# A change to a kernel

A Trainium2 kernel in raw Bass. Each change is traced through the code before it is run; then its result is given, and at the end why.

## The inputs

From the reference program:

~~~python
D_MODEL = 1024
BATCH = 1
SEQ = 512
DEPTH = 2
SSM_GROUP = 16
N_GROUPS = D_MODEL // SSM_GROUP
SSM_STATE = 64
N_HEADS = 16
HEAD_DIM = D_MODEL // N_HEADS
ATTN_DIM = N_HEADS * HEAD_DIM
D_FF = 4 * D_MODEL
Q_BLOCK = 128
N_A_LAYERS = DEPTH // 2
N_B_LAYERS = DEPTH - N_A_LAYERS
RMS_EPS = 1e-6
DT_MIN = 1e-3
DT_MAX = 1e-1
DEPTH_2 = 1
MEM_LEN = 256
DIFF_HEADS = 8
DIFF_HEAD_DIM = 64
DIFF_V_DIM = 2 * DIFF_HEAD_DIM
DIFF_QK_WIDTH = DIFF_HEADS * 2 * DIFF_HEAD_DIM
DIFF_WIDTH = DIFF_HEADS * DIFF_V_DIM
CONV_WIDTH = D_MODEL
CONV_K = 3
MEM_HEADS = 4
MEM_HEAD_DIM = 256
MEM_WIDTH = MEM_HEADS * MEM_HEAD_DIM
N_BRANCH = 3
D_FF_2 = 4 * D_MODEL
NORM_EPS = 1e-6
MASK_VALUE = -1e30
SPLIT_SIZES = (DIFF_QK_WIDTH, DIFF_QK_WIDTH, DIFF_WIDTH, 3 * CONV_WIDTH, MEM_WIDTH, N_BRANCH * D_MODEL)
SPLIT_POINTS = tuple(int(v) for v in np.cumsum(SPLIT_SIZES)[:-1])
PROJ_WIDTH = int(sum(SPLIT_SIZES))
_drawn_inputs = setup_inputs
def setup_inputs(seed=0):
    out = dict(first_inputs(seed))
    for name, value in second_inputs(seed + 1).items():
        if name != "x":
            out[name + "_2"] = value
    return out
def setup_inputs(seed=0):
    import zlib
    import numpy as np
    out = dict(_drawn_inputs(seed))
    spreads = {}
    factors = {'ssm_a_re': 64.0,
     'norm_mem_g_2': 8.0,
     'q_norm_g_2': 6.577,
     'k_norm_g_2': 6.163,
     'lam_k1_2': 2.997,
     'lam_q2_2': 24.141,
     'lam_k2_2': 64.0,
     'subln_g_2': 11.855,
     'mq_norm_g_2': 8.0,
     'mk_norm_g_2': 8.0,
     'norm_mlp_g_2': 3.802}
    for name, (base, spread) in spreads.items():
        noise = np.random.default_rng([zlib.crc32(name.encode()), seed]).standard_normal(out[name].shape)
        drawn = base * np.exp(spread * noise) if base else spread * noise
        out[name] = __import__('jax').numpy.asarray(drawn.astype(out[name].dtype))
    for name, factor in factors.items():
        out[name] = (out[name] * factor).astype(out[name].dtype)
    return out
~~~

## The kernel

This version passes the check below. Parts that the changes do not touch are left out, as marked.

~~~python
import math
from contextlib import ExitStack
import numpy as np
import concourse.bass as bass
from concourse import mybir
F32 = mybir.dt.float32
F32R = mybir.dt.float32r
ACT = mybir.ActivationFunctionType
ALU = mybir.AluOpType
AX = mybir.AxisListType
P = 128
D = 1024
L = 512
KC = D // P
# ... lines 15 to 17 left out
EPS = 1e-6
# ... lines 19 to 29 left out
HD = 64
# ... lines 31 to 34 left out
STAGES = [("glu", 16)]
# ... lines 36 to 43 left out
FIRST, COUNT, NSLAB = {}, dict(STAGES), 0
for _n, _c in STAGES:
    FIRST[_n] = NSLAB
# ... lines 47 to 51 left out
PERS = [D, 256, 128]
LAM_INIT = 0.8 - 0.6 * math.exp(-0.3 * 0)
class Slab:
    def __init__(self, at, idx, it, body):
        self.at, self.idx, self.it, self.body = at, idx, it, body
    def done(self, d=0):
        n = self.at + d + 1
        return n if self.it is None else self.it * self.body + n
    def raw_full(self, d=0):
        n = 16 * ((self.at + d) // RAW + 1)
        return n if self.it is None else self.it * (16 * self.body // RAW) + n
    def chunk(self, per=1):
        n = self.idx // per
        return n if self.it is None else self.it * (self.body // per) + n
class Counts:
    def __init__(self):
        self.n, self.it, self.per = {}, None, {}
    def up(self, sem, by=1):
        self.n[sem] = self.n.get(sem, 0) + by
        return self.now(sem)
    def now(self, sem, d=0):
        n = self.n.get(sem, 0) + d
        return n if self.it is None or not self.per.get(sem) else self.it * self.per[sem] + n
def loop(eng, cnt, times, per):
    before = {s: cnt.n.get(s, 0) for s in per}
    with eng.Fori(0, times) as it:
        cnt.it, cnt.per = it, per
        yield it
        cnt.it, cnt.per = None, {}
# ... lines 81 to 83 left out
def slabs(eng, cnt, name, per, body=4, peel=0):
# ... lines 85 to 97 left out
def two_blocks(nc, a):
    ctx = ExitStack()
    base = 16512
    KB = 1024
    def at(name, off, shape, dt=F32):
        return nc.alloc_sbuf_tensor_at(name, [P] + list(shape), dt, offset=base + off)
    R = at("resid", 0, [KC, L])
# ... lines 105 to 108 left out
    P1, P2, P3, P4 = (64 + 32 * i for i in range(4))
    XH, XL = at("x_hi", P1 * KB, [KC, L], F32R), at("x_lo", (P1 + 16) * KB, [KC, L], F32R)
    AH, AL = at("a_hi", P2 * KB, [KC, L], F32R), at("a_lo", (P2 + 16) * KB, [KC, L], F32R)
    QH, QL = at("q_hi", P3 * KB, [KC, L], F32R), at("q_lo", (P3 + 16) * KB, [KC, L], F32R)
    KH, KL = at("k_hi", P4 * KB, [KC, L], F32R), at("k_lo", (P4 + 16) * KB, [KC, L], F32R)
    VH2, VL2 = at("v2_hi", P2 * KB, [TB, D], F32R), at("v2_lo", (P2 + 16) * KB, [TB, D], F32R)
    NE = TB * (TB + 1) // 2 * P
    FKH, FKL = at("fox_kh", P4 * KB, [2, L], F32R), at("fox_kl", (P4 + 4) * KB, [2, L], F32R)
    FVH, FVL = at("fox_vh", (P4 + 8) * KB, [2, TB, P], F32R), at("fox_vl", (P4 + 12) * KB, [2, TB, P], F32R)
    F_E = at("fox_e", (P4 + 16) * KB, [NE])
    F_PH, F_PL = at("fox_ph", (P4 + 21) * KB, [NE], F32R), at("fox_pl", (P4 + 26) * KB, [NE], F32R)
    FQ, FK = at("fox_fq", 48 * KB, [HEADS // 4, L], F32R), at("fox_fk", 56 * KB, [HEADS // 4, L], F32R)
    FNH, FNL = at("f_nh", (P3 + 8) * KB, [L], F32R), at("f_nl", (P3 + 10) * KB, [L], F32R)
    FPH, FPL = at("f_ph", (P3 + 12) * KB, [L], F32R), at("f_pl", (P3 + 14) * KB, [L], F32R)
    FZ, FS, FT, ONES16 = (at(n, (P3 + 24 + 2 * i) * KB, [L]) for i, n in enumerate(("f_z", "f_s", "f_t", "f_one")))
# ... lines 124 to 130 stand in the diff
    M_PH, M_PL = at("mem_ph", (P2 + 16) * KB, [MB, L], F32R), at("mem_pl", (P2 + 20) * KB, [MB, L], F32R)
    MKH, MKL = at("mk_hi", P4 * KB, [KC, ML], F32R), at("mk_lo", (P4 + 8) * KB, [KC, ML], F32R)
    MVH, MVL = at("mv_hi", (P4 + 16) * KB, [MB, D], F32R), at("mv_lo", (P4 + 24) * KB, [MB, D], F32R)
    so = 48 * KB
    def ss(name, nbytes, shape, dt=F32):
        nonlocal so
# ... lines 137 to 163 left out
    def sm(name, shape, dt=F32):
        nonlocal so
        n = int(np.prod(shape)) * 4
        n += -n % 32
        so += n
        assert so <= lim, (name, so, lim)
        return at(name, so - n, shape, dt)
    RB = sm("rms", [L])
    T, T2, SQ, ACC, PSQ = (sm(n, [L]) for n in ("t", "t2", "sq", "acc", "psq"))
    VAL = at("val", (P2 + 28) * KB, [L])
    ident = sm("ident", [P])
    onesd = sm("ones", [P])
    bo64 = sm("ones64", [P])
    bo16 = PSQ[:, 0:P]
    maskr, identr = sm("mask_r", [P], F32R), sm("ident_r", [P], F32R)
# ... lines 179 to 187 stand in the diff
    SA = {}
    for tile, names in ((T2, "logdt are aim gain skip dt er zr"), (SQ, "th ph sin cos n den fr fi"),
                        (ACC, "t0 t1 wr wi s1 s2 s3 num"), (T, "var root rms w_si_r w_si_i")):
        for i, n in enumerate(names.split()):
            SA[n] = tile[:, i * G:(i + 1) * G]
    def pb(name):
        return ctx.enter_context(nc.psum_tensor(name, [P, 512], F32))
    with ctx:
# ... lines 196 to 199 left out
        TR = [pb("tr0"), pb("tr1"), pb("tr2")]
        AUX = TR[2]
        MS = [SC[qb // 2][:, qb % 2 * ML:(qb % 2 + 1) * ML] for qb in range(TB)]
        MO = (SC[2], TR[2])
        def sem(name):
            return ctx.enter_context(nc.semaphore(name))
        s_raw = [sem(f"raw_full{i}") for i in range(RAW)]
        s_hi, s_lo = sem("w_hi_done"), sem("w_lo_done")
        s_used, s_evac = sem("slab_used"), sem("slab_evac")
        s_x, s_hid = sem("x_ready"), sem("hid_ready")
        s_t, s_h = sem("t_ready"), sem("h_ready")
        s_step, s_astep, s_pstep = sem("dve_step"), sem("act_step"), sem("pool_step")
        s_in = [sem(f"in{i}") for i in range(7)]
        s_out = sem("out_written")
        s_ss, s_ms, s_v, s_rt = sem("sumsq_ready"), sem("meansq_ready"), sem("var_ready"), sem("root_ready")
        s_sig, s_sq, s_tp = sem("sig_ready"), sem("square_ready"), sem("transposed")
        s_const = sem("consts_ready")
        s_rows, s_frow = sem("f_rows"), [sem(f"f_ready{q}") for q in range(4)]
        s_sc, s_mx, s_e, s_p = sem("scores_done"), sem("max_ready"), sem("exp_ready"), sem("probs_ready")
        s_ph, s_pl, s_o, s_oh = sem("probs_hi"), sem("probs_lo"), sem("attn_out"), sem("attn_hi")
        s_tab, s_b0, s_dk, s_cl, s_wt, s_wtt, s_wi = (sem(n) for n in ("tables_ready", "b0_ready", "d_diag_ready", "cl_ready", "wt_ready", "wt_transposed", "wi_ready"))
        s_k, s_kp, s_vk, s_vr, s_yk, s_yr = (sem(n) for n in ("kernels_done", "kp_ready", "inflow_done", "inflow_read", "within_done", "within_read"))
        s_mt = [sem(f"mt_full{i}") for i in range(2)]
        s_u, s_usq, s_ug, s_usum = (sem(n) for n in ("u_ready", "u_squares", "u_gain", "u_sum"))
        s_state, s_y2, s_z = (sem(n) for n in ("states_ready", "y2_done", "z_ready"))
        s_zd, s_zb = ([sem(f"{n}{i}") for i in range(ZP)] for n in ("z_dram", "zb_full"))
# ... lines 226 to 232 stand in the diff
        def _(sp):
            def load(slot, slab, full):
                sp.dma_start(raw[:, slot, :], a["w"][bass.ds(slab, 1), :, :].rearrange("a p n -> (a p) n")).then_inc(full, 16)
            sp.wait_ge(s_in[0], 16)
            sp.dma_start(U[:], a["x_a"]).then_inc(s_in[6], 16)
            sp.wait_ge(s_in[5], 32)
# ... lines 239 to 252 left out
            for n in range(KC):
                sp.wait_ge(s_evac, NSLAB - KC + n + 1)
                sp.dma_start(a["out"][:, n, :], R[:, n, :]).then_inc(s_out, 16)
            sp.wait_ge(s_out, 16 * KC)
        @block.tensor
        def _(pe):
            c = Counts()
            def linear(sl, xh, xl, cols=L, mid=None, ready=None):
                b = (sl.at) % 2
                pe.wait_ge(s_lo, sl.done())
                if sl.at >= 2:
                    pe.wait_ge(s_evac, sl.done(-2))
                out = LIN[b][:, 0:cols]
                for k in range(KC):
                    if ready is not None:
                        pe.wait_ge(s_x, ready(k))
                    if k == 3 and mid is not None:
                        mid()
                    w = slice(k * P, (k + 1) * P)
                    nc.tensor.matmul(out, WH[:, b, w], xh[:, k, 0:cols], start=(k == 0), stop=False)
                    nc.tensor.matmul(out, WH[:, b, w], xl[:, k, 0:cols], start=False, stop=False)
                    last = nc.tensor.matmul(out, WL[:, b, w], xh[:, k, 0:cols], start=False, stop=(k == KC - 1))
                last.then_inc(s_used, 1)
            def mean_square(cols=L, wait=True):
                pe.wait_ge(s_ss, c.up(s_ss))
                nc.tensor.matmul(AUX[:, 0:cols], onesd[:], ACC[:, 0:cols], start=True, stop=True).then_inc(s_ms, 1)
# ... lines 279 to 313 left out
            pe.sem_inc(s_wtt, 1)
# ... lines 315 to 358 left out
            def mlp(name):
                ready = chunks()
                hid0 = c.now(s_hid)
                buf = [(AH, AL), (QH, QL)]
                for part in ("up0", "up1", "down0", "up2", "down1", "up3", "down2", "down3"):
                    q = int(part[-1])
                    if part[:-1] == "up":
                        stage(f"{name}.{part}", XH, XL, L, ready, True)
                        ready = None
                    else:
                        pe.wait_ge(s_hid, hid0 + KC * (q + 1))
                        stage(f"{name}.{part}", *buf[q % 2])
                c.up(s_hid, KC * QUARTERS)
            mlp("mlp1")
            def to_keys(name, xh, xl, cols=L, blocks=TB):
# ... lines 374 to 379 left out
                for sl in slabs(pe, c, name, {s_x: 4}, peel=1):
                    def mid():
# ... lines 382 to 386 left out
                pe.wait_ge(s_evac, FIRST[name] + COUNT[name])
# ... lines 388 to 415 left out
            def causal_values(out, vh, vl, ph, pl, cols):
                for kb in range(TB):
# ... lines 418 to 420 left out
                    dst = out[:, kb * P:L]
# ... lines 422 to 449 left out
            for pair in range(HEADS // 2):
# ... lines 451 to 460 left out
                if more:
                    linear(nxt[1], AH, AL)
                pe.wait_ge(s_x, x + (2 if more else 1))
                causal_transposes(F_E)
                if more:
                    linear(nxt[2], AH, AL)
                probs_out(pair)
                pe.wait_ge(s_e, c.up(s_e, TB))
                if more:
                    pe.wait_ge(s_x, x + 3)
                    fox_scores(2 * pair + 2)
                    pe.wait_ge(s_evac, nxt[2].done())
                    values_turn()
# ... lines 474 to 490 stand in the diff
            c.up(s_x, 2 * KC)
            to_keys("dif_v", XH, XL)
            pe.wait_ge(s_x, c.now(s_x))
            def dif_scores(h, comp):
                causal_scores(QH[:, h, :], QL[:, h, :], KH[:, h, :], KL[:, h, :], slice(HD * comp, HD * comp + HD), None)
# ... lines 496 to 498 left out
            for h in range(DH):
                for i in range(2):
                    linear(Slab(FIRST["conv"] + 3 * h + i, 3 * h + i, None, 0), XH, XL)
# ... lines 502 to 512 left out
                nc.tensor.matmul(AUX[:], onesd[:], SQ[:], start=True, stop=True).then_inc(s_ms, 1)
# ... lines 514 to 566 left out
            stage("merge_o", KH, KL, ready=chunks())
            mlp("mlp3")
        @block.scalar
        def _(act):
            c = Counts()
            def split_hi(sl):
                if sl.at + 2 >= NSLAB: return
                b, r = (sl.at + 2) % 2, (sl.at + 2) % RAW
                act.wait_ge(s_raw[r], sl.raw_full(2))
                if sl.at >= 0:
                    act.wait_ge(s_used, sl.done())
                nc.scalar.activation(WH[:, b, :], raw[:, r, :], ACT.Copy).then_inc(s_hi, 1)
            def f32(ap):
                return ap.bitcast(F32)
            def hi(dst, src, scale=1.0):
# ... lines 582 to 588 stand in the diff
            for dst, name in ((Cre, "c_re"), (Cim, "c_im")):
                act.dma_start(dst[:], a[name]).then_inc(s_in[4], 16)
            act.dma_start(VECT[:], a["vecs"]).then_inc(s_in[2], 16)
            act.dma_start(COLT[:], a["cols"]).then_inc(s_in[2], 16)
            act.wait_ge(s_in[0], 16)
            nc.scalar.activation(SA["dt"], SA["logdt"], ACT.Exp).then_inc(s_astep, 1)
            act.wait_ge(s_v, c.up(s_v))
            nc.scalar.activation(SA["er"], SA["zr"], ACT.Exp).then_inc(s_astep, 1)
            act.wait_ge(s_v, c.up(s_v))
            nc.scalar.activation(SA["sin"], SA["th"], ACT.Sin).then_inc(s_astep, 1)
            nc.scalar.activation(SA["cos"], SA["ph"], ACT.Sin).then_inc(s_astep, 1)
            act.wait_ge(s_in[6], 16)
            for h in range(2):
                g = slice(h * G // 2, (h + 1) * G // 2)
                nc.scalar.activation(Y[:, g, :], U[:, g, :], ACT.Square).then_inc(s_usq, 1)
# ... lines 604 to 632 left out
            def within_read(b):
                act.wait_ge(s_yk, c.up(s_yk))
                nc.scalar.activation(Y[:, bass.ds(b * GB, GB), :].rearrange("p g k -> p (g k)"), TR[2][:], ACT.Copy).then_inc(s_yr, 1)
# ... lines 636 to 643 left out
            act.dma_start(R[:], a["x_b"]).then_inc(s_in[1], 16)
# ... lines 645 to 657 left out
            for k in range(KC):
                if k % (KC // ZP) == 0:
                    act.wait_ge(s_zb[k // (KC // ZP)], 16)
                hi(QH[:, k, :], ZB[:, k, :])
            def row(t, n):
                return t[:, bass.ds(n, 1), :].rearrange("p a t -> p (a t)") if not isinstance(n, int) else t[:, n, :]
            def gain(name, n):
                v = vec[name]
                return v[:, bass.ds(n, 1)] if not isinstance(n, int) else v[:, n:n + 1]
            act.wait_ge(s_in[2], 32)
            for sl in slabs(act, c, "glu", {s_t: 2}, peel=1):
                split_hi(sl)
                if sl.idx % 2:
                    n = sl.chunk(2)
                    act.wait_ge(s_used, sl.done())
                    nc.scalar.activation(SQ[:].rearrange("p (k j) -> p j k", j=CH),
# ... lines 674 to 680 stand in the diff
                    q = int(part[-1])
                    up = part[:-1] == "up"
                    for sl in slabs(act, c, f"{name}.{part}", {s_t: 4} if up else {}):
                        split_hi(sl)
                        if up:
                            act.wait_ge(s_t, c.up(s_t))
# ... lines 687 to 694 stand in the diff
                    split_hi(sl)
                    act.wait_ge(s_tp, c.up(s_tp))
# ... lines 697 to 702 stand in the diff
                split_hi(sl)
                if j % 3 < 2:
                    act.wait_ge(s_evac, sl.done())
                    hi(dst, T[:])
            act.wait_ge(s_v, c.up(s_v))
            nc.scalar.activation(FT[hd, :], FS[hd, :], ACT.Exp, scale=-1.0).then_inc(s_rt, 1)
            fox_in(0, QH[:, 0, :])
            act.wait_ge(s_v, c.up(s_v))
            nc.scalar.activation(FT[hd, :], FT[hd, :], ACT.Ln).then_inc(s_rt, 1)
            fox_in(1, FKH[:, 0, :])
            act.wait_ge(s_rows, 2)
            def forget_rows(q):
                for r, (dst, src) in enumerate(((FQ, FPH), (FQ, FPL), (FK, FNH), (FK, FNL))):
                    act.dma_start(dst[32 * q + r:32 * q + r + 1, :, :].bitcast(F32), src[q:HEADS:4, :].bitcast(F32)).then_inc(s_frow[q], 16)
# ... lines 717 to 723 left out
            def causal_hi(dst):
                act.wait_ge(s_tp, c.up(s_tp))
                for bank, n in ((0, L), (1, L), (2, 2 * P)):
                    nc.scalar.activation(dst[:, bank * L:bank * L + n], TR[bank][:, 0:n], ACT.Copy).then_inc(s_ph, 1)
            def fox_out(par, ch):
                rows = slice(HD * par, HD * par + HD)
                act.wait_ge(s_o, c.up(s_o))
                nc.scalar.activation(row(QH[rows], ch), TR[0][rows, :], ACT.Copy).then_inc(s_oh, 1)
# ... lines 732 to 753 left out
                if more:
                    causal_exps(F_E)
                    fox_v_hi((pair + 1) % 2)
            def residual_hi(name, g):
                for sl in slabs(act, c, name, {}):
# ... lines 759 to 773 stand in the diff
                        act.wait_ge(s_t, c.up(s_t))
                        hi(dst[:, i, :], bufs[i % len(bufs)][:, 0:cols])
                for i in range(COUNT[name]):
                    sl = Slab(FIRST[name] + i, i, None, 0)
                    act.wait_ge(s_evac, sl.done())
# ... lines 779 to 792 stand in the diff
            def dif_out(n):
                act.wait_ge(s_t, c.up(s_t))
                hi(QH[:, n, :], T[:])
            causal_exps(D_E[0], 0)
            for h in range(DH):
                conv = [Slab(FIRST["conv"] + 3 * h + i, 3 * h + i, None, 0) for i in range(3)]
# ... lines 799 to 801 left out
                split_hi(conv[0])
                split_hi(conv[1])
# ... lines 804 to 807 left out
                act.wait_ge(s_t, c.up(s_t))
                hi(KH[:, h, :], CY[:, h, :])
                act.wait_ge(s_o, c.up(s_o))
                nc.scalar.activation(T[:], TR[0][:], ACT.Copy).then_inc(s_oh, 1)
                nc.scalar.activation(SQ[:], TR[0][:], ACT.Square).then_inc(s_sq, 1)
                root(ACC[:], AUX[:], 2 * HD)
            dif_out(DH - 1)
            def mixed(name, b):
                for sl in slabs(act, c, name, {s_mg: 2}):
                    split_hi(sl)
                    if sl.idx % 2 == 0:
                        act.wait_ge(s_evac, sl.done())
                        nc.scalar.activation(SQ[:], T[:], ACT.Sigmoid, bias=gain(b, sl.chunk(2))).then_inc(s_sig, 1)
                    else:
                        c.up(s_mg)
            act.wait_ge(s_evac, FIRST["conv"] + COUNT["conv"])
# ... lines 824 to 834 left out
            def mem_exps():
                for qb in range(TB):
                    if qb % 2 == 0:
                        act.wait_ge(s_mx, c.up(s_mx))
                    nc.scalar.activation(M_E[:, qb, :], MS[qb], ACT.Exp,
                                         bias=mx[:, 0, qb:qb + 1], accum_out=sums[:, 0, qb:qb + 1]).then_inc(s_e, 1)
            mem_exps()
            for h in range(MH):
                split_hi(Slab(FIRST["mem_g"] + 2 * h, 2 * h, None, 0))
                act.wait_ge(s_tp, c.up(s_tp))
                for kb in range(MB):
                    nc.scalar.activation(M_PH[:, kb, :], TR[kb][:], ACT.Copy).then_inc(s_ph, 1)
# ... lines 847 to 852 left out
            act.wait_ge(s_evac, FIRST["mem_g"] + COUNT["mem_g"])
            for n in range(KC):
                nc.scalar.activation(MG[n][:], MG[n][:], ACT.Sigmoid, bias=gain("bg2", n)).then_inc(s_sig, 1)
# ... lines 856 to 862 left out
        def _(dve):
            c = Counts()
            TT, STT, TS = nc.vector.tensor_tensor, nc.vector.scalar_tensor_tensor, nc.vector.tensor_scalar
            def after(ins):
                ins.then_inc(s_step, 1)
                dve.wait_ge(s_step, c.up(s_step))
            def f32(ap):
                return ap.bitcast(F32)
            def split_lo(sl):
                if sl.at + 2 >= NSLAB: return
                b, r = (sl.at + 2) % 2, (sl.at + 2) % RAW
                dve.wait_ge(s_hi, sl.done(2))
                TT(WL[:, b, :], raw[:, r, :], f32(WH[:, b, :]), ALU.subtract).then_inc(s_lo, 1)
            def lo(dst, src, h, ready, scale=1.0):
                dve.wait_ge(s_h, c.up(s_h))
                STT(out=dst, in0=src, scalar=scale, in1=f32(h), op0=ALU.mult, op1=ALU.subtract).then_inc(ready, 1)
                c.up(ready)
            def row(t, n):
                return t[:, bass.ds(n, 1), :].rearrange("p a t -> p (a t)") if not isinstance(n, int) else t[:, n, :]
            def gain(name, n):
                v = vec[name]
                return v[:, bass.ds(n, 1)] if not isinstance(n, int) else v[:, n:n + 1]
            def split_read():
                dve.wait_ge(s_x, c.now(s_x))
            def inv_root(y, ms, t, eps=EPS):
                dve.wait_ge(s_rt, c.up(s_rt))
                after(STT(out=t, in0=y, scalar=-0.5, in1=y, op0=ALU.mult, op1=ALU.mult))
                after(STT(out=t, in0=ms, scalar=eps, in1=t, op0=ALU.add, op1=ALU.mult))
                after(STT(out=y, in0=t, scalar=1.5, in1=y, op0=ALU.add, op1=ALU.mult))
            def inv_rms(y, ms, cols=L, per=D):
                inv_root(y, ms, T2[:, 0:cols], EPS * per / D)
            dve.wait_ge(s_in[0], 16)
            dve.wait_ge(s_astep, 1)
            TT(SA["zr"], SA["are"], SA["dt"], ALU.mult).then_inc(s_v, 1)
# ... lines 897 to 907 left out
            TS(SA["th"], SA["th"], PI, -PI, ALU.min, ALU.max).then_inc(s_v, 1)
# ... lines 909 to 933 left out
            dve.wait_ge(s_in[2], 32)
            dve.wait_ge(s_in[5], 32)
# ... lines 936 to 957 left out
            dve.sem_inc(s_tab, 1)
            dve.wait_ge(s_usum, 1)
            nc.vector.tensor_reduce(SA["var"], AUX[:].rearrange("p (g k) -> p k g", k=NK), axis=AX.X, op=ALU.add).then_inc(s_v, 1)
# ... lines 961 to 972 left out
            for it in loop(dve, c, BATCHES, {s_step: 2}):
# ... lines 974 to 981 left out
                TT(WT[:], WT[:], TW[:], ALU.add).then_inc(s_wt, 1)
# ... lines 983 to 1004 left out
            for h in range(2):
# ... lines 1006 to 1008 left out
                dve.sem_inc(s_state, 1)
            for b in range(BATCHES):
# ... lines 1011 to 1013 left out
                TT(ys, ys, SC[b % 2][:], ALU.add).then_inc(s_ysum, 1)
# ... lines 1015 to 1018 left out
            dve.wait_ge(s_in[1], 16)
            for sl in slabs(dve, c, "glu", {s_sig: 2, s_t: 2, s_h: 2, s_x: 2}, peel=1):
# ... lines 1021 to 1025 left out
                else:
# ... lines 1027 to 1029 left out
                    TT(T[:], VAL[:], SQ[:], ALU.mult).then_inc(s_evac, 1)
                    dve.wait_ge(s_evac, sl.done())
                    TT(row(R, n), row(R, n), T[:], ALU.add).then_inc(s_t, 1)
                    split_lo(sl)
                    dve.wait_ge(s_t, c.up(s_t))
                    lo(row(XL, n), row(R, n), row(XH, n), s_x, gain("mlp0", n))
            def mlp(name, next_gain):
                inv_rms(RB[:], AUX[:])
                hid = ((AH, AL), (QH, QL))
                for part in ("up0", "up1", "down0", "up2", "down1", "up3", "down2", "down3"):
                    q = int(part[-1])
                    up = part[:-1] == "up"
                    last = q == QUARTERS - 1
                    for sl in slabs(dve, c, f"{name}.{part}", {s_t: 4, s_h: 4, s_hid: 4} if up else {s_h: 4 * len(next_gain), s_x: 4 * len(next_gain)} if last else {}):
                        dve.wait_ge(s_used, sl.done())
                        n = sl.chunk()
                        if up:
                            TT(T[:], LIN[sl.at % 2][:], RB[:], ALU.mult).then_inc(s_evac, 1)
                            dve.wait_ge(s_evac, sl.done())
                            STT(out=T2[:], in0=T[:], scalar=0.0, in1=T[:], op0=ALU.max, op1=ALU.mult).then_inc(s_t, 1)
                            split_lo(sl)
                            dve.wait_ge(s_t, c.up(s_t))
                            h, l = hid[q % 2]
                            lo(row(l, n), T2[:], row(h, n), s_hid)
                        else:
                            dve.wait_ge(s_evac, sl.done(-1))
                            TT(row(R, n), row(R, n), LIN[sl.at % 2][:], ALU.add).then_inc(s_evac, 1)
                            split_lo(sl)
                            if last and next_gain:
                                dve.wait_ge(s_evac, sl.done())
                                for g, h, l in next_gain:
                                    lo(row(l, n), row(R, n), row(h, n), s_x, gain(g, n))
                dve.wait_ge(s_evac, FIRST[name + ".down3"] + KC)
            mlp("mlp1", (("mix1", XH, XL), ("kv", AH, AL)))
            def keys(name, rb, h, l, cols=L, blocks=TB):
                for sl in slabs(dve, c, name, {s_h: 4, s_x: 4}):
                    dve.wait_ge(s_used, sl.done())
                    TT((T, T2)[sl.idx % 2][:, 0:cols], LIN[sl.at % 2][:, 0:cols], rb, ALU.mult).then_inc(s_evac, 1)
# ... lines 1068 to 1083 left out
            TT(FZ[hd, :], LIN[f_slab.at % 2][hd, :], RB[hd, :], ALU.mult).then_inc(s_evac, 1)
# ... lines 1085 to 1087 left out
            STT(out=FS[hd, :], in0=FZ[hd, :], scalar=-1.0, in1=FZ[hd, :], op0=ALU.mult, op1=ALU.max).then_inc(s_v, 1)
            fox_in(0, HD ** -0.5, QH[:, 0, :], QL[:, 0, :])
            dve.wait_ge(s_rt, c.up(s_rt))
            TS(FT[hd, :], FT[hd, :], 1.0, None, ALU.add).then_inc(s_v, 1)
            nc.vector.memset(ONES16[hd, :], 1.0)
            dve.wait_ge(s_rt, c.up(s_rt))
# ... lines 1094 to 1099 left out
            TS(FPL[hd, :], f32(FNL[hd, :]), -1.0, None, ALU.mult).then_inc(s_rows, 1)
# ... lines 1101 to 1112 left out
            def fox_probs():
                dve.wait_ge(s_e, c.up(s_e, TB))
                after(nc.vector.reciprocal(rs[:, 0, :], sums[:, 0, :]))
                for qb in (q for bank in BANKS for q in bank):
                    e = F_E[:, E_OFF[qb]:E_OFF[qb] + (qb + 1) * P]
                    TS(e, e, rs[:, 0, qb:qb + 1], None, ALU.mult).then_inc(s_p, 1)
            def fox_out(par, ch):
                rows = slice(HD * par, HD * par + HD)
                dve.wait_ge(s_oh, c.up(s_oh))
                TT(row(QL[rows], ch), TR[0][rows, :], f32(row(QH[rows], ch)), ALU.subtract).then_inc(s_x, 1)
# ... lines 1123 to 1146 left out
                    fox_v_lo(n)
            def residual(name, g):
                for sl in slabs(dve, c, name, {s_h: 4, s_x: 4}):
                    n = sl.chunk()
                    dve.wait_ge(s_used, sl.done())
                    TT(row(R, n), row(R, n), LIN[sl.at % 2][:], ALU.add).then_inc(s_evac, 1)
# ... lines 1153 to 1168 stand in the diff
                r = nc.vector.tensor_reduce(lam2[:, i:i + 1], T[:, 0:HD], axis=AX.X, op=ALU.add)
# ... lines 1170 to 1184 stand in the diff
                        lo(l[:, i, :], bufs[i % len(bufs)][:, 0:cols], h[:, i, :], s_x)
                for i in range(COUNT[name]):
                    sl = Slab(FIRST[name] + i, i, None, 0)
                    dve.wait_ge(s_used, sl.done())
                    split_read()
# ... lines 1190 to 1196 stand in the diff
                    dve.wait_ge(s_evac, sl.done())
                    for j in range(group):
                        s = bufs[(i - group + 1 + j) % len(bufs)][:, 0:cols]
                        STT(out=s, in0=s, scalar=col[gs[j]], in1=ACC[:, 0:cols], op0=ALU.mult, op1=ALU.mult).then_inc(s_t, 1)
                        c.up(s_t)
                los(COUNT[name] - group)
            head_norm("dif_q", RB[:], ["qg"], QH, QL, (T, VAL))
            head_norm("dif_k", RB[:], ["kg"], KH, KL, (T, VAL))
            keys("dif_v", RB[:], VH2, VL2)
            def dif_probs():
                dve.wait_ge(s_e, c.up(s_e, 2 * TB))
                after(nc.vector.reciprocal(rs[:], sums[:]))
                after(TS(rs[:, 1, :], rs[:, 1, :], nlam[:], None, ALU.mult))
                for qb in (q for bank in BANKS for q in bank):
                    s = slice(E_OFF[qb], E_OFF[qb] + (qb + 1) * P)
                    after(TS(D_E[0][:, s], D_E[0][:, s], rs[:, 0, qb:qb + 1], None, ALU.mult))
                    STT(out=D_E[0][:, s], in0=D_E[1][:, s], scalar=rs[:, 1, qb:qb + 1], in1=D_E[0][:, s],
                        op0=ALU.mult, op1=ALU.add).then_inc(s_p, 1)
            def dif_norm():
                inv_rms(ACC[:], AUX[:], L, 2 * HD)
                dve.wait_ge(s_oh, c.up(s_oh))
                STT(out=T[:], in0=T[:], scalar=col["sub"], in1=ACC[:], op0=ALU.mult, op1=ALU.mult).then_inc(s_t, 1)
# ... lines 1219 to 1222 left out
            for h in range(DH):
# ... lines 1224 to 1230 left out
                TT(u, LIN[conv[0].at % 2][:], RB[:], ALU.mult).then_inc(s_evac, 1)
# ... lines 1232 to 1250 left out
                TT(y, y, RB[:], ALU.mult).then_inc(s_t, 1)
# ... lines 1252 to 1255 left out
            def mixed(name, first=False):
                per = {s_sig: 2, s_mg: 2}
                for sl in slabs(dve, c, name, per):
                    dve.wait_ge(s_used, sl.done())
                    if sl.idx % 2 == 0:
                        split_read()
                        TT(T[:], LIN[sl.at % 2][:], RB[:], ALU.mult).then_inc(s_evac, 1)
# ... lines 1263 to 1266 left out
                    if first:
                        TT(row(M, n), LIN[sl.at % 2][:], SQ[:], ALU.mult).then_inc(s_evac, 1)
                        split_lo(sl)
                        dve.sem_inc(s_mg, 1)
                        c.up(s_mg)
                        continue
                    TT(T2[:], LIN[sl.at % 2][:], SQ[:], ALU.mult).then_inc(s_evac, 1)
                    split_lo(sl)
                    dve.wait_ge(s_evac, sl.done())
                    TT(row(M, n), row(M, n), T2[:], ALU.add).then_inc(s_mg, 1)
# ... lines 1277 to 1292 left out
            def mem_gate(i):
                sl = Slab(FIRST["mem_g"] + i, i, None, 0)
                dve.wait_ge(s_used, sl.done())
                TT(MG[i][:], LIN[sl.at % 2][:], RB[:], ALU.mult).then_inc(s_evac, 1)
                split_lo(sl)
            mem_max()
            for h in range(MH):
                dve.wait_ge(s_e, c.up(s_e, TB))
                after(nc.vector.reciprocal(rs[:, 0, :], sums[:, 0, :]))
                for qb in range(TB):
                    TS(M_E[:, qb, :], M_E[:, qb, :], rs[:, 0, qb:qb + 1], None, ALU.mult).then_inc(s_p, 1)
# ... lines 1304 to 1311 left out
                for j in range(2):
                    dve.wait_ge(s_oh, c.up(s_oh))
                    TT(QL[:, 2 * h + j, :], MO[j][:], f32(QH[:, 2 * h + j, :]), ALU.subtract).then_inc(s_x, 1)
                    c.up(s_x)
            for n in range(KC):
                sl = Slab(FIRST["mem_o"] + n, n, None, 0)
                dve.wait_ge(s_used, sl.done())
                dve.wait_ge(s_sig, c.up(s_sig))
                if n:
                    dve.wait_ge(s_mg, c.now(s_mg))
                TT(T2[:], LIN[sl.at % 2][:], MG[n][:], ALU.mult).then_inc(s_evac, 1)
                split_lo(sl)
                dve.wait_ge(s_evac, sl.done())
# ... lines 1325 to 1330 stand in the diff
        def _(pool):
            c = Counts()
            g_ = nc.gpsimd
            def after(ins):
                ins.then_inc(s_pstep, 1)
                pool.wait_ge(s_pstep, c.up(s_pstep))
            after(g_.memset(onesd[:], 1.0 / D))
            for i, per in enumerate(PERS):
                after(g_.memset(epsc[:, i:i + 1], EPS * per / D))
            after(g_.memset(bo64[:], 0.0))
            after(g_.memset(bo16, 0.0))
            after(g_.memset(ident[:], 0.0))
            after(g_.memset(maskf, 0.0))
            after(g_.affine_select(out=ident[:], in_=ident[:], compare_op=ALU.not_equal, fill=1.0, base=0,
                                   pattern=[[-1, P]], channel_multiplier=1))
            after(g_.affine_select(out=maskf, in_=maskf, compare_op=ALU.is_ge, fill=-1e30, base=0,
                                   pattern=[[-1, P]], channel_multiplier=1))
            after(g_.tensor_copy(maskr[:], maskf))
            after(g_.tensor_copy(identr[:], ident[:]))
            for i in range(P // HD):
                after(g_.memset(bo64[i * HD:(i + 1) * HD, i * HD:(i + 1) * HD], 1.0 / HD))
            b16 = bo16.rearrange("p (b c) -> p b c", c=GC)
            after(g_.memset(bo16, 1.0 / D))
            after(g_.affine_select(out=b16, in_=b16, compare_op=ALU.is_ge, fill=0.0, base=0,
                                   pattern=[[-GC, CH], [0, GC]], channel_multiplier=1))
            after(g_.affine_select(out=b16, in_=b16, compare_op=ALU.is_ge, fill=0.0, base=GC - 1,
                                   pattern=[[GC, CH], [0, GC]], channel_multiplier=-1))
            pool.sem_inc(s_const, 1)
            pool.wait_ge(s_in[0], 16)
            pool.wait_ge(s_in[6], 16)
            g_.tensor_tensor(V[:], U[:], SA["gain"].unsqueeze(2).to_broadcast([P, G, NK]), ALU.mult).then_inc(s_ug, 1)
# ... lines 1362 to 1364 left out
            pool.wait_ge(s_in[4], 32)
            pool.wait_ge(s_tab, 1)
            for b in range(BATCHES):
# ... lines 1368 to 1375 left out
                g_.tensor_tensor(clb, clb, TC[:], ALU.add).then_inc(s_cl, 1)
            def square_sum(src, n, cols=L):
                if isinstance(n, int) and n == 0:
                    after(g_.tensor_tensor(ACC[:, 0:cols], src, src, ALU.mult))
                else:
                    after(g_.tensor_tensor(PSQ[:, 0:cols], src, src, ALU.mult))
                    after(g_.tensor_tensor(ACC[:, 0:cols], ACC[:, 0:cols], PSQ[:, 0:cols], ALU.add))
            for n in range(KC):
                pool.wait_ge(s_t, c.up(s_t))
                square_sum(R[:, n, :], n)
            pool.sem_inc(s_ss, 1)
            def residual_squares(stage):
                for n in range(KC):
                    pool.wait_ge(s_evac, FIRST[stage] + n + 1)
                    square_sum(R[:, n, :], n)
                pool.sem_inc(s_ss, 1)
            residual_squares("mlp1.down3")
            g_.memset(FQ[:].bitcast(F32), 1.0)
# ... lines 1394 to 1406 stand in the diff
            pool.sem_inc(s_ss, 1)
            residual_squares("merge_o")
TWO_PI = (6.28125, float(np.float32(0.0019350051879882812)), float(np.float32(2 * math.pi - 6.28125 - 0.0019350051879882812)))
def kernel(**inputs):
    import concourse.bacc as bacc
# ... lines 1412 to 1418 left out
    def mlp(w1, w2):
        up, down = cols(w1), [cols(w2[q * D:(q + 1) * D]) for q in range(QUARTERS)]
        ups = [up[q * KC:(q + 1) * KC] for q in range(QUARTERS)]
        return [ups[0], ups[1], down[0], ups[2], down[1], ups[3], down[2], down[3]]
# ... lines 1423 to 1440 left out
    vecs = dict(mlp0=x["mlp_norm"][0], mix1=x["mix_norm"][1], kv=x["kv_norm"], mlp1=x["mlp_norm"][1],
                final=x["final_norm"], mix_2=x["norm_mix_g_2"][0], memg=x["norm_mem_g_2"][0],
# ... lines 1443 to 1463 left out
    lamv = np.concatenate([x[n][0] for n in ("lam_q1_2", "lam_k1_2", "lam_q2_2", "lam_k2_2")])
    arrays = dict(
# ... lines 1466 to 1469 left out
        lamv=np.broadcast_to(lamv[None, :], (P, 4 * HD)),
# ... lines 1471 to 1478 left out
~~~

## The check

Each version is built for the chip and then run in the instruction-level simulator with its race detector on. The run must end, and the outputs must be finite and agree with the reference within bounds. A version can fail by a data race, a semaphore race, a deadlock, NaN or inf, wrong values, a read of memory that it has not written, or a refusal by the build. The simulator fills memory that was never written with NaN and refuses most reads of bytes that still belong to an earlier tile. The race detector takes semaphore waits and drains, with what follows from them, as order. Queue order serves between TensorE's matmuls and transposes, except in the row-tile case below; on another engine it does not order a compute instruction's write after an earlier compute instruction's read, whatever the distance. It also counts as data races, when nothing orders them, two engines on one PSUM bank and 32-partition quadrant, reads included; two matmuls from different row tiles of one tiling mode into one bank and quadrant; and two Pool instructions in which different Q7 cores both read or both write the same 16 partitions, the cores being counted from each operand's start partition. A wait on an engine's compute instruction covers its earlier compute instructions. Most reads of SBUF or PSUM bytes last written under another tensor's name are refused, padding included.

## Change 1, to the kernel above

~~~diff
--- before.py
+++ after.py
@@ -124,7 +124,7 @@
     D_E = [at(f"dif_e{i}", (48 + 5 * i) * KB, [NE]) for i in range(2)]
     D_PL, D_PH = at("dif_pl", 53 * KB, [NE], F32R), at("dif_ph", 58 * KB, [NE], F32R)
     CU, CY = at("conv_u", P4 * KB, [KC, L]), at("conv_y", (P4 + 16) * KB, [KC, L])
-    XQ = at("x_sq", P2 * KB, [KC, L])
+    XQ, XQG = at("x_sq", P2 * KB, [KC, L]), at("x_gain_sq", (P2 + 16) * KB, [KC, L])
     MX = at("mem_x", P2 * KB, [KC, ML])
     MXH, MXL = at("mem_xh", (P2 + 8) * KB, [KC, ML], F32R), at("mem_xl", (P2 + 16) * KB, [KC, ML], F32R)
     M_E = at("mem_e", (P2 + 8) * KB, [TB, ML])
@@ -179,9 +179,10 @@
     VECT, COLT = sm("vecs", [len(VECS), KC]), sm("cols", [len(COLS)])
     vec = {n: VECT[:, i, :] for i, n in enumerate(VECS)}
     col = {n: COLT[:, i:i + 1] for i, n in enumerate(COLS)}
-    lamv = at("lam_v", 62 * KB, [4 * HD])
+    lamv = at("lam_v", (P4 + 31) * KB, [4 * HD])
     mx, sums, rs = sm("mx", [2, TB]), sm("sums", [2, TB]), sm("rs", [2, TB])
-    lam2, nlam, epsc = sm("lam2", [2]), sm("nlam", [1]), sm("epsc", [len(PERS)])
+    lam2, nlam, epsc = sm("lam2", [2]), sm("nlam", [1]), sm("epsc", [len(PERS) + 1])
+    vec["final_mix"] = sm("final_mix", [KC])[:]
     MBUF = (T, VAL, at("val2", (P2 + 24) * KB, [L]), at("val3", (P2 + 30) * KB, [L]))
     MG = [at(f"mem_gate{i}", (P2 + off) * KB, [L]) for i, off in enumerate((0, 2, 4, 6, 12, 14, 24, 30))]
     MRB = at("mem_rms", (P2 + 26) * KB, [ML])
@@ -226,7 +227,8 @@
         s_mg = sem("merged_ready")
         s_ysum = sem("y_sum")
         s_memin = sem("mem_in")
-        s_xq = sem("x_squared")
+        s_xq, s_xsum, s_xcomb = sem("x_squared"), sem("x_sums_ready"), sem("x_sums_combined")
+        s_gfm, s_rnorm = sem("final_mix_ready"), sem("resid_normed")
         maskf = RB[:, 0:P]
         block = ctx.enter_context(nc.Block())
         @block.sync
@@ -474,17 +476,21 @@
             c.up(s_x, SPLITS * HEADS // 2)
             stage("fox_o", QH, QL, ready=lambda k: X0 + 3 + SPLITS * k + (4 if k < KC - 1 else 2))
             mlp("mlp2")
-            mean_square()
+            def final_mean_squares():
+                pe.wait_ge(s_xcomb, 1)
+                nc.tensor.matmul(AUX[:], onesd[:], SQ[:], start=True, stop=True).then_inc(s_ms, 1)
+                nc.tensor.matmul(TR[1][:], onesd[:], ACC[:], start=True, stop=True).then_inc(s_ms, 1)
             def head_norm(name, ones, xh, xl, cols=L, group=1, ready=None):
                 def means(i):
                     pe.wait_ge(s_sq, c.up(s_sq))
                     nc.tensor.matmul(AUX[:, 0:cols], ones[:], SQ[:, 0:cols],
                                      start=i % group == 0, stop=i % group == group - 1).then_inc(s_ms, 1)
                 for i in range(COUNT[name]):
-                    linear(Slab(FIRST[name] + i, i, None, 0), xh, xl, cols, (lambda: means(i - 1)) if i else None,
-                           None if i else ready)
-                    if i == 0 and ready is not None:
-                        mean_square()
+                    late = i == 1 and ready is not None
+                    mid = None if i == 0 else final_mean_squares if late else (lambda: means(i - 1))
+                    linear(Slab(FIRST[name] + i, i, None, 0), xh, xl, cols, mid, None if i else ready)
+                    if late:
+                        means(0)
                 means(COUNT[name] - 1)
             head_norm("dif_q", bo64, XH, XL, ready=chunks())
             head_norm("dif_k", bo64, XH, XL)
@@ -582,7 +588,8 @@
                 nc.scalar.activation(dst, src, ACT.Copy, scale=scale).then_inc(s_h, 1)
             def root(y, ms, per=D, ready=s_ms):
                 act.wait_ge(ready, c.up(ready))
-                nc.scalar.activation(y, ms, ACT.Abs_reciprocal_sqrt, bias=epsc[:, PERS.index(per):PERS.index(per) + 1]).then_inc(s_rt, 1)
+                i = PERS.index(per) if per else len(PERS)
+                nc.scalar.activation(y, ms, ACT.Abs_reciprocal_sqrt, bias=epsc[:, i:i + 1]).then_inc(s_rt, 1)
             act.dma_start(T2[:, 0:5 * G], a["ssm_s"]).then_inc(s_in[0], 16)
             for dst, name in ((Bre, "b_re"), (Bim, "b_im")):
                 act.dma_start(dst[:], a[name]).then_inc(s_in[5], 16)
@@ -674,7 +681,7 @@
                                          LIN[sl.at % 2][:].rearrange("p (j k) -> p j k", j=CH), ACT.Sigmoid).then_inc(s_sig, 1)
                     act.wait_ge(s_t, c.up(s_t))
                     hi(row(XH, n), row(R, n), gain("mlp0", n))
-            def mlp(name, next_gain):
+            def mlp(name, next_gain, squares=False):
                 root(RB[:], AUX[:])
                 buf = (AH, QH)
                 for part in ("up0", "up1", "down0", "up2", "down1", "up3", "down2", "down3"):
@@ -687,8 +694,12 @@
                             hi(row(buf[q % 2], sl.chunk()), T2[:])
                         elif q == QUARTERS - 1 and next_gain:
                             act.wait_ge(s_evac, sl.done())
+                            n = sl.chunk()
                             for g, dst in next_gain:
-                                hi(row(dst, sl.chunk()), row(R, sl.chunk()), gain(g, sl.chunk()))
+                                hi(row(dst, n), row(R, n), gain(g, n))
+                            if squares:
+                                nc.scalar.activation(row(XQ, n), row(R, n), ACT.Square).then_inc(s_xq, 1)
+                                nc.scalar.activation(row(XQG, n), row(R, n), ACT.Square, scale=gain("final", n)).then_inc(s_xq, 1)
             mlp("mlp1", (("mix1", XH), ("kv", AH)))
             def keys(name, dst, blocks=TB):
                 for sl in slabs(act, c, name, {s_tp: 4}):
@@ -697,6 +708,7 @@
                     hi(dst[:, 0:blocks, bass.ds(sl.chunk() * P, P)], TR[0][:, 0:blocks * P].rearrange("p (b d) -> p b d", b=blocks))
             root(RB[:], AUX[:])
             split_hi(Slab(FIRST["fox_f"], 0, None, 0))
+            act.dma_start(lamv[:], a["lamv"]).then_inc(s_in[3], 16)
             hd = slice(0, HEADS)
             def fox_in(j, dst):
                 sl = Slab(FIRST["fox_qkv"] + j, j, None, 0)
@@ -759,15 +771,14 @@
                     split_hi(sl)
                     act.wait_ge(s_evac, sl.done())
                     hi(row(XH, sl.chunk()), row(R, sl.chunk()), gain(g, sl.chunk()))
+            act.wait_ge(s_v, c.up(s_v))
+            nc.scalar.activation(lam2[:], lam2[:], ACT.Exp).then_inc(s_rt, 1)
             residual_hi("fox_o", "mlp1")
-            mlp("mlp2", ())
-            root(RB[:], AUX[:])
-            act.dma_start(lamv[:], a["lamv"]).then_inc(s_in[3], 16)
-            for n in range(KC):
-                act.wait_ge(s_t, c.up(s_t))
-                hi(XH[:, n, :], R[:, n, :], vec["mix_2"][:, n:n + 1])
-                nc.scalar.activation(XQ[:, n, :], R[:, n, :], ACT.Square).then_inc(s_xq, 1)
-            root(RB[:], AUX[:])
+            act.wait_ge(s_gfm, 1)
+            mlp("mlp2", (("final_mix", XH),), True)
+            split_hi(Slab(FIRST["dif_q"], 0, None, 0))
+            root(RB[:], AUX[:], None)
+            root(PSQ[:], TR[1][:])
             def head_norm(name, dst, bufs, cols=L, group=1, per=D):
                 def his(first):
                     for i in range(first, first + group):
@@ -779,14 +790,13 @@
                     nc.scalar.activation(SQ[:, 0:cols], bufs[i % len(bufs)][:, 0:cols], ACT.Square).then_inc(s_sq, 1)
                     if i and i % group == 0:
                         his(i - group)
-                    split_hi(sl)
+                    if sl.at != FIRST["dif_q"]:
+                        split_hi(sl)
                     if i % group == group - 1:
                         root(ACC[:, 0:cols], AUX[:, 0:cols], per)
                     else:
                         act.wait_ge(s_ms, c.up(s_ms))
                 his(COUNT[name] - group)
-            act.wait_ge(s_v, c.up(s_v))
-            nc.scalar.activation(lam2[:], lam2[:], ACT.Exp).then_inc(s_rt, 1)
             head_norm("dif_q", QH, (T, VAL))
             head_norm("dif_k", KH, (T, VAL))
             keys("dif_v", VH2)
@@ -1153,16 +1163,6 @@
                     split_lo(sl)
                     dve.wait_ge(s_evac, sl.done())
                     lo(row(XL, n), row(R, n), row(XH, n), s_x, gain(g, n))
-            residual("fox_o", "mlp1")
-            mlp("mlp2", ())
-            inv_rms(RB[:], AUX[:])
-            for n in range(KC + 1):
-                if n < KC:
-                    STT(out=R[:, n, :], in0=R[:, n, :], scalar=gain("final", n), in1=RB[:], op0=ALU.mult, op1=ALU.mult).then_inc(s_t, 1)
-                    c.up(s_t)
-                if n:
-                    lo(XL[:, n - 1, :], R[:, n - 1, :], XH[:, n - 1, :], s_x, gain("mix_2", n - 1))
-            inv_rms(RB[:], AUX[:])
             dve.wait_ge(s_in[3], 16)
             for i in range(2):
                 after(TT(T[:, 0:HD], lamv[:, 2 * i * HD:(2 * i + 1) * HD], lamv[:, (2 * i + 1) * HD:(2 * i + 2) * HD], ALU.mult))
@@ -1170,15 +1170,26 @@
                 if i == 0:
                     after(r)
             r.then_inc(s_v, 1)
-            dve.wait_ge(s_rt, c.up(s_rt))
-            after(TT(nlam[:], lam2[:, 1:2], lam2[:, 0:1], ALU.subtract))
-            TS(nlam[:], nlam[:], -LAM_INIT, None, ALU.add)
+            TT(vec["final_mix"], vec["final"], vec["mix_2"], ALU.mult).then_inc(s_gfm, 1)
             TS(col["qg"], col["qg"], HD ** -0.5, None, ALU.mult)
             TS(col["sub"], col["sub"], (1.0 - LAM_INIT) * (2 * HD / D) ** 0.5, None, ALU.mult)
             for n in ("mq0", "mq1", "mk0", "mk1"):
                 scale = (2 * P / D) ** 0.5 * ((2 * P) ** -0.5 if n[1] == "q" else 1.0)
                 i = TS(col[n], col[n], scale, None, ALU.mult)
             after(i)
+            dve.wait_ge(s_rt, c.up(s_rt))
+            after(TT(nlam[:], lam2[:, 1:2], lam2[:, 0:1], ALU.subtract))
+            after(TS(nlam[:], nlam[:], -LAM_INIT, None, ALU.add))
+            residual("fox_o", "mlp1")
+            dve.wait_ge(s_gfm, 1)
+            mlp("mlp2", (("final_mix", XH, XL),))
+            split_lo(Slab(FIRST["dif_q"], 0, None, 0))
+            dve.wait_ge(s_xsum, 1)
+            STT(out=SQ[:], in0=ACC[:], scalar=EPS, in1=PSQ[:], op0=ALU.mult, op1=ALU.add).then_inc(s_xcomb, 1)
+            inv_root(RB[:], AUX[:], T2[:], EPS * EPS)
+            inv_root(PSQ[:], TR[1][:], T2[:])
+            def norm_resid(n):
+                STT(out=R[:, n, :], in0=R[:, n, :], scalar=gain("final", n), in1=PSQ[:], op0=ALU.mult, op1=ALU.mult).then_inc(s_rnorm, 1)
             def head_norm(name, rb, gs, h, l, bufs, cols=L, group=1, per=D):
                 def los(first):
                     for i in range(first, first + group):
@@ -1190,7 +1201,10 @@
                     TT(bufs[i % len(bufs)][:, 0:cols], LIN[sl.at % 2][:, 0:cols], rb, ALU.mult).then_inc(s_evac, 1)
                     if i and i % group == 0:
                         los(i - group)
-                    split_lo(sl)
+                    if sl.at != FIRST["dif_q"]:
+                        split_lo(sl)
+                    if name == "dif_k":
+                        norm_resid(i)
                     if i % group < group - 1:
                         continue
                     inv_rms(ACC[:, 0:cols], AUX[:, 0:cols], cols, per)
@@ -1325,6 +1339,7 @@
                 TT(M[:, n, :], M[:, n, :], T2[:], ALU.add).then_inc(s_mg, 1)
                 c.up(s_mg)
                 lo(KL[:, n, :], M[:, n, :], KH[:, n, :], s_x)
+            dve.wait_ge(s_rnorm, KC)
             residual("merge_o", "mlp_2")
             mlp("mlp3", ())
         @block.gpsimd
@@ -1394,13 +1409,11 @@
             after(g_.memset(FK[:].bitcast(F32), 1.0))
             pool.sem_inc(s_rows, 1)
             residual_squares("fox_o")
-            residual_squares("mlp2.down3")
-            pool.wait_ge(s_xq, 2)
-            after(g_.tensor_tensor(ACC[:], XQ[:, 0, :], XQ[:, 1, :], ALU.add))
-            for n in range(2, KC):
-                pool.wait_ge(s_xq, n + 1)
-                after(g_.tensor_tensor(ACC[:], ACC[:], XQ[:, n, :], ALU.add))
-            pool.sem_inc(s_ss, 1)
+            for n in range(1, KC):
+                pool.wait_ge(s_xq, 2 * (n + 1))
+                for total, squares in ((PSQ, XQG), (ACC, XQ)):
+                    after(g_.tensor_tensor(total[:], squares[:, 0, :] if n == 1 else total[:], squares[:, n, :], ALU.add))
+            pool.sem_inc(s_xsum, 1)
             pool.wait_ge(s_memin, 16)
             for n in range(KC):
                 square_sum(MX[:, n, :], n, ML)
~~~

### Trace

1. Hunks in order.
- XQG added at P2+16, 16 KiB.
- `lamv` moves from 62 KB to P4+31; `epsc` widens from 3 to 4 columns; `vec["final_mix"]` is a new [P, KC] tile.
- New semaphores `s_xsum`, `s_xcomb`, `s_gfm`, `s_rnorm`.
- TensorE: `mean_square` is replaced by `final_mean_squares` (AUX, TR[1]), run as `mid` of `dif_q` slab 1.
- ScalarE: `root` takes `per=None`, index 3 of `epsc`; squares are taken in `mlp2.down3`; the lamv DMA and lam2 Exp move earlier.
- VectorE: lambda work moves ahead of `fox_o`; final norm folds into RB and PSQ; `norm_resid` runs in `dif_k`; a wait on `s_rnorm` precedes `merge_o`.
- Pool: running sums of XQ and XQG, then `s_xsum`.

2. XQ and XQG cover P2 to P2+32, which is AH and AL. Does `mlp2` still read them? The stage order ends `up3, down2, down3`; down2 reads AH/AL (q=2, even) and down3 reads QH/QL. ScalarE writes XQ chunk n after `act.wait_ge(s_evac, sl.done())`, and that evacuation follows `dve.wait_ge(s_used, sl.done())` of a down3 slab. TensorE matmuls complete in program order, so all down2 reads have ended. VAL (P2+28) lies on XQG chunk 6; its first later write is `dif_q` slab 1 on VectorE, after `dve.wait_ge(s_xsum, 1)`, so Pool has finished with it.

3. XH and XL are rewritten in down3. Their last reader is up3, earlier in PE order, and the evacuation wait covers it. The gain `final_mix` is written by `TT(vec["final_mix"], ...).then_inc(s_gfm, 1)`; ScalarE waits `s_gfm` 1 before `mlp2` and VectorE waits it too. Sources `final` and `mix_2` were loaded under `s_in[2]` 32. The tile adds 32 bytes; `epsc` goes from 12 to 16 bytes, both padded to 32. The total against `lim` cannot be formed.

4. lamv at P4+31 is 4*64*4 = 1 KiB, the last KiB of KL. F_PL starts at P4+26 and has 1280*4 = 5 KiB, so it ends at P4+31 exactly. Fox buffers therefore miss it. The DMA waits on nothing itself but follows `root(RB[:], AUX[:])`, hence mlp1. VectorE reads lamv after `s_in[3]` 16, with `after`, well before `dif_k` writes KL. Earlier users in the left-out SSM lines are not visible.

5. Is T free when the lambda products move ahead of `fox_o`? T's ScalarE reads in `hi(dst, T[:])` are acknowledged through `s_h` in `lo`. VectorE's own reads precede the last `after(nc.vector.reciprocal(...))` of `fox_probs`, whose wait covers earlier instructions. The second reduction's read of T is covered by `after(i)` before `mlp2.up0` writes T.

6. Counts for `s_rt`. ScalarE now increments: lam2 Exp, mlp2 root, RB root, PSQ root. VectorE waits: nlam, mlp2 `inv_rms`, RB `inv_root`, PSQ `inv_root`. Same order. `s_v` has no other increment between the old place and the new one. `s_ss`: Pool drops two increments and TensorE drops two waits. `s_xq`: two per chunk; Pool waits 4 at n=1, 10 at n=4, 16 at n=7, matching eight chunks.

7. Deadlock at `dif_q`? Slab 0 needs no xcomb. ScalarE `split_hi(dif_q 0)` waits `s_used` of slab 0, then fills slab 2; VectorE's `split_lo` follows. Slab 1 was split while the last down3 slab was handled. TensorE reaches k=3 of slab 1 and waits `s_xcomb`, which VectorE raises after `s_xsum`; Pool needs only `s_xq` 16. Then the two `s_ms` increments release both roots. Then `means(0)` waits `s_sq`, which follows the slab 0 evacuation. That evacuation does not depend on slab 1 ending. No cycle.

8. SQ, ACC and PSQ hand-off. VectorE writes SQ from ACC and PSQ and raises `s_xcomb`; TensorE reads SQ and ACC. ScalarE's next write of PSQ follows the second `s_ms`, and SQ is rewritten by Square later still. AUX and TR[1] are different banks from LIN. Algebra: mean(x²g²) + EPS·mean(x²) + EPS² is the folded variance, so the bias needed at the RB root is EPS².

9. Who writes that bias? `i = PERS.index(per) if per else len(PERS)` with `PERS = [D, 256, 128]` gives 3 for `root(RB[:], AUX[:], None)`, so the operand is `epsc[:, 3:4]`. The only printed writer is Pool's
`for i, per in enumerate(PERS): after(g_.memset(epsc[:, i:i+1], EPS * per / D))`,
with i = 0, 1, 2. The diff touches neither `PERS` nor that loop, and no hunk contains a memset of column 3.

10. Could a left-out line cover it? Left-out lines are unchanged, and in the passing version `epsc` had three columns, so none could address column 3 by index; Pool's constant section is printed in full around the loop and has no whole-tile write. The column was padding before. In the `sm` area each tile advances `so`, so no other named `sm` tile writes those bytes.

11. Consequence. The ACTIVATE computes func(scale·in + bias), with the bias as a per-partition operand, per the Trainium skill's page "ScalarE: Activation LUTs". All 128 partitions of the bias are unwritten bytes, filled with NaN. If the read were let through, RB would be NaN, then `inv_root` on RB, then every `dif_q` evacuation. VectorE's immediate `EPS * EPS` does not mend it, since y itself is NaN.

12. Remaining places. `norm_resid(i)` in `dif_k` runs for i = 0 to 7, giving `s_rnorm` 8 = KC, and `merge_o` waits for KC. R's ScalarE readers in down3 ended before `s_xsum` (16 increments). PSQ is next written by Pool after `s_memin`; the DMA line for it is left out, but MX lies on P2, where VH2 lives until differential attention ends.

13. Weighing. The races and counts examined close. One fault is certain on every schedule: column 3 of `epsc` is read by ScalarE and written by nobody. Its first manifestation is the read of unwritten memory, with NaN in RB as the rival reading of the same fault. The forecast is a failure at the first `root(..., None)`.

Verdict before the run: it reads memory that it has not written, or goes out of bounds (chance of passing: 4 in 100).

### Result

The version read memory that it had not written, or went out of bounds.

~~~text
RuntimeError: Attempt to read data for sbuf tensor epsc_149 (id: 106) accessed memory that's uninitialized
~~~

## Trying a fix

Steps 9 and 10 found this fault: the refused tensor `epsc_149` is `epsc`, whose column 3 `root(RB[:], AUX[:], None)` takes as bias and no printed line fills. The repair must put `EPS * EPS` there; Pool's constant block, ahead of `s_const`, already fills columns 0 to 2.

~~~diff
--- before.py
+++ after.py
@@ -1353,4 +1353,5 @@
             for i, per in enumerate(PERS):
                 after(g_.memset(epsc[:, i:i + 1], EPS * per / D))
+            after(g_.memset(epsc[:, len(PERS):len(PERS) + 1], EPS * EPS))
             after(g_.memset(bo64[:], 0.0))
             after(g_.memset(bo16, 0.0))
~~~

The memset fills all 128 partitions of column 3 with the constant that the folded variance and VectorE's `inv_root` use. Its `after` raises and counts `s_pstep` together, and `s_const` follows it, so no count or tile size changes. The run stopped before the final norms, `norm_resid` and the new PSQ use were exercised; a hidden race or a wrong value there is the remaining risk. Traced by hand, those hand-offs close, so a pass is likely. Chance of passing: 87 in 100.

The patched version passed the check.

The pass confirms the added memset and leaves no second fault in this check; the patched version was not run on a chip. The patch cures the fault and gives up no part of the change. The forecast is wrong that the stopped run had not exercised "the new PSQ use": `root(RB[:], AUX[:], None)` waits for `s_ms`, which follows `s_xcomb`, so Pool's sums in PSQ had been made and read. Only its later uses were still ahead.

## Why change 1 failed

The rule comes from the check: a version can fail by a read of memory that it has not written, and this read of the bias was refused. Before the change `root` could only pass an index from `PERS.index(per)`, and Pool's loop over the same `PERS` fills each such column.

On a chip the results could be wrong too: the Trainium skill's page "ScalarE: Activation LUTs" gives `func(scale * in + bias)`, so whatever bytes stood there would enter RB. Leftover bytes that happened to be tiny would do little.

The trace in hindsight. Steps 9 and 10 decided it, and they hold. Step 2 holds too: VAL at P2+28 is 12 KiB into XQG, which at 2 KiB a chunk is chunk 6, and AL, which XQG covers, is last read by the same down2 stage as AH. Step 4 left the older users of the lamv bytes open and step 12 the `s_memin` line; both rest on left-out lines. The pass of the patched version clears those doubts for the checker.

To carry over. When a change widens a constants tile and adds an index for the new column, check that some write, in the loop that fills the tile or beside it, fills that column before the first read.
